# Per-head RMS statistics of q and k in the second block's projection phase: token-major sums and inverses, transposed back through the TensorEngine

A Trainium2 kernel in raw Bass, reviewed for correctness before it was run.

## The reference

~~~python
import math
import jax, jax.numpy as jnp
from jax import lax
import numpy as np
D_MODEL = 1024
BATCH = 1
SEQ = 2048
DEPTH = 2
N_A_LAYERS = DEPTH // 2
N_B_LAYERS = DEPTH - N_A_LAYERS
CONV_WIDTH = 3
N_HEADS = 8
HEAD_DIM = 64
ATT_WIDTH = N_HEADS * HEAD_DIM
Q_BLOCK = 128
RMS_EPS = 1e-6
def _rmsnorm(x, g):
    xf = x.astype(jnp.float32)
    y = xf * lax.rsqrt(jnp.mean(xf * xf, axis=-1, keepdims=True) + RMS_EPS)
    return (y * g.astype(jnp.float32)).astype(x.dtype)
def _causal_depthwise_conv(u, w):
    return lax.conv_general_dilated(
        u, w[:, None, :].astype(u.dtype),
        window_strides=(1,),
        padding=[(CONV_WIDTH - 1, 0)],
        dimension_numbers=("NWC", "WIO", "NWC"),
        feature_group_count=u.shape[-1])
def _short_conv_mixer(h, w_in, w_conv, w_out):
    u = h @ w_in
    b_gate, c_gate, xin, g = jnp.split(u, 4, axis=-1)
    y = b_gate * _causal_depthwise_conv(c_gate * xin, w_conv)
    return (y * jax.nn.silu(g)) @ w_out
def _stick_breaking_attention(q, k, v):
    seq = q.shape[2]
    n_blocks = seq // Q_BLOCK
    scale = HEAD_DIM ** -0.5
    qf = q.astype(jnp.float32)
    kf = k.astype(jnp.float32)
    vf = v.astype(jnp.float32)
    outs = []
    for blk in range(n_blocks):
        q0 = blk * Q_BLOCK
        kl = q0 + Q_BLOCK
        qb = qf[:, :, q0:kl]
        z = jnp.einsum("bhqd,bhkd->bhqk", qb, kf[:, :, :kl]) * scale
        q_pos = q0 + jnp.arange(Q_BLOCK)
        mask = jnp.arange(kl)[None, :] < q_pos[:, None]
        log_one_minus = jnp.where(mask, jax.nn.log_sigmoid(-z), 0.0)
        rev = lax.cumsum(log_one_minus, axis=3, reverse=True)
        weights = jnp.exp(jnp.where(mask, z + rev, -jnp.inf))
        outs.append(jnp.einsum("bhqk,bhkd->bhqd", weights, vf[:, :, :kl]))
    o = jnp.concatenate(outs, axis=2)
    return o.astype(q.dtype)
def first_inputs(seed: int = 0) -> dict:
    key = jax.random.key(seed)
    ks = jax.random.split(key, 12)
    D = D_MODEL
    s = D ** -0.5
    f32 = jnp.float32
    return {
        "x": jax.random.normal(ks[0], (BATCH, SEQ, D), f32),
        "norm_a": 1.0 + 0.02 * jax.random.normal(ks[1], (N_A_LAYERS, D), f32),
        "w_in_a": s * jax.random.normal(ks[2], (N_A_LAYERS, D, 4 * D), f32),
        "conv_a": (CONV_WIDTH ** -0.5) * jax.random.normal(ks[3], (N_A_LAYERS, CONV_WIDTH, D), f32),
        "w_out_a": s * jax.random.normal(ks[4], (N_A_LAYERS, D, D), f32),
        "norm_kv": 1.0 + 0.02 * jax.random.normal(ks[5], (D,), f32),
        "w_kv": s * jax.random.normal(ks[6], (D, 2 * ATT_WIDTH), f32),
        "norm_b": 1.0 + 0.02 * jax.random.normal(ks[7], (N_B_LAYERS, D), f32),
        "w_in_b": s * jax.random.normal(ks[8], (N_B_LAYERS, D, 2 * ATT_WIDTH), f32),
        "w_out_b": (ATT_WIDTH ** -0.5) * jax.random.normal(ks[9], (N_B_LAYERS, ATT_WIDTH, D), f32),
        "norm_f": 1.0 + 0.02 * jax.random.normal(ks[10], (D,), f32),
    }
def first_block(x, norm_a, w_in_a, conv_a, w_out_a, norm_kv, w_kv, norm_b, w_in_b, w_out_b, norm_f):
    bsz, seq, _ = x.shape
    k = v = None
    for layer in range(DEPTH):
        if layer < N_A_LAYERS:
            i = layer
            h = _rmsnorm(x, norm_a[i])
            x = x + _short_conv_mixer(h, w_in_a[i], conv_a[i], w_out_a[i])
            if layer == N_A_LAYERS - 1:
                kv = _rmsnorm(x, norm_kv) @ w_kv
                k, v = jnp.split(kv, 2, axis=-1)
                k = k.reshape(bsz, seq, N_HEADS, HEAD_DIM).transpose(0, 2, 1, 3)
                v = v.reshape(bsz, seq, N_HEADS, HEAD_DIM).transpose(0, 2, 1, 3)
        else:
            j = layer - N_A_LAYERS
            h = _rmsnorm(x, norm_b[j])
            q, g = jnp.split(h @ w_in_b[j], 2, axis=-1)
            q = q.reshape(bsz, seq, N_HEADS, HEAD_DIM).transpose(0, 2, 1, 3)
            o = _stick_breaking_attention(q, k, v)
            o = o.transpose(0, 2, 1, 3).reshape(bsz, seq, ATT_WIDTH)
            x = x + (o * jax.nn.silu(g)) @ w_out_b[j]
    return _rmsnorm(x, norm_f)
DEPTH_2 = 1
D_MIX = 1024
POOL_WINDOWS = (2, 4, 8, 16)
POOL_WIDTH = 512
POOL_GROUP = POOL_WIDTH // len(POOL_WINDOWS)
N_KV_HEADS = 2
ATTN_WIDTH = N_HEADS * HEAD_DIM
KV_WIDTH = N_KV_HEADS * HEAD_DIM
N_IDX_HEADS = 8
IDX_DIM = 64
TOPK_MAX = 256
ROPE_THETA = 10000.0
EPS = 1e-6
SPLITS = (POOL_WIDTH, POOL_WIDTH, ATTN_WIDTH, KV_WIDTH, KV_WIDTH, ATTN_WIDTH,
          N_IDX_HEADS * IDX_DIM, IDX_DIM, N_IDX_HEADS)
D_IN_PROJ = 2888
def rms_norm(x, w):
    xf = x.astype(jnp.float32)
    y = xf * lax.rsqrt(jnp.mean(xf * xf, axis=-1, keepdims=True) + EPS)
    return (y * w.astype(jnp.float32)).astype(x.dtype)
def rope(x, pos):
    d = x.shape[-1]
    half = d // 2
    freqs = ROPE_THETA ** (-jnp.arange(half, dtype=jnp.float32) / half)
    ang = pos.astype(jnp.float32)[:, None] * freqs[None, :]
    cos = jnp.cos(ang)[None, :, None, :]
    sin = jnp.sin(ang)[None, :, None, :]
    xf = x.astype(jnp.float32)
    x1, x2 = xf[..., :half], xf[..., half:]
    out = jnp.concatenate([x1 * cos - x2 * sin, x2 * cos + x1 * sin], axis=-1)
    return out.astype(x.dtype)
def pool_mixer(u, w_pool, pool_scale):
    B, S, _ = u.shape
    ug = u.reshape(B, S, len(POOL_WINDOWS), POOL_GROUP).astype(jnp.float32)
    cs = jnp.cumsum(ug, axis=1)
    n_avail = jnp.arange(1, S + 1)
    means = []
    for g, w in enumerate(POOL_WINDOWS):
        csg = cs[:, :, g]
        lag = jnp.pad(csg, ((0, 0), (w, 0), (0, 0)))[:, :S]
        cnt = jnp.minimum(n_avail, w).astype(jnp.float32)[None, :, None]
        means.append((csg - lag) / cnt)
    pooled = jnp.stack(means, axis=2) - ug
    mixed = jnp.einsum('bsgc,gcd->bsgd', pooled, w_pool.astype(jnp.float32))
    mixed = mixed.reshape(B, S, POOL_WIDTH) * pool_scale.astype(jnp.float32)
    return mixed.astype(u.dtype)
def dsa_attention(q, k, v, q_idx, k_idx, w_idx):
    B, S = q.shape[0], q.shape[1]
    nb = S // Q_BLOCK
    k_top = min(TOPK_MAX, S // 4)
    grp = N_HEADS // N_KV_HEADS
    key_pos = jnp.arange(S)
    kf_idx = k_idx.astype(jnp.float32)
    def to_blocks(a):
        return jnp.moveaxis(a.reshape(B, nb, Q_BLOCK, *a.shape[2:]), 1, 0)
    def one_block(args):
        blk, qb, qib, wb = args
        q_pos = blk * Q_BLOCK + jnp.arange(Q_BLOCK)
        logits = jnp.einsum('bqhd,bsd->bqhs', qib.astype(jnp.float32), kf_idx) * (IDX_DIM ** -0.5)
        score = jnp.einsum('bqhs,bqh->bqs', jax.nn.relu(logits),
                           wb.astype(jnp.float32)) * (N_IDX_HEADS ** -0.5)
        causal = key_pos[None, :] <= q_pos[:, None]
        score = jnp.where(causal[None], score, -jnp.inf)
        _, sel = lax.top_k(score, k_top)
        valid = sel <= q_pos[None, :, None]
        k_sel = jax.vmap(lambda kk, ii: kk[ii])(k, sel)
        v_sel = jax.vmap(lambda vv, ii: vv[ii])(v, sel)
        qg = qb.reshape(B, Q_BLOCK, N_KV_HEADS, grp, HEAD_DIM).astype(jnp.float32)
        s = jnp.einsum('bqhgd,bqkhd->bqhgk', qg, k_sel.astype(jnp.float32)) * (HEAD_DIM ** -0.5)
        s = jnp.where(valid[:, :, None, None, :], s, -jnp.inf)
        p = jax.nn.softmax(s, axis=-1)
        o = jnp.einsum('bqhgk,bqkhd->bqhgd', p, v_sel.astype(jnp.float32))
        return o.reshape(B, Q_BLOCK, ATTN_WIDTH).astype(q.dtype)
    out = lax.map(one_block, (jnp.arange(nb), to_blocks(q), to_blocks(q_idx), to_blocks(w_idx)))
    return jnp.moveaxis(out, 0, 1).reshape(B, S, ATTN_WIDTH)
def second_inputs(seed: int = 0) -> dict:
    key = jax.random.key(seed)
    ks = jax.random.split(key, 12)
    f32 = jnp.float32
    x = jax.random.normal(ks[0], (BATCH, SEQ, D_MODEL), f32)
    c = jax.random.normal(ks[1], (BATCH, D_MODEL), f32)
    norm_w = 1.0 + 0.1 * jax.random.normal(ks[2], (DEPTH_2, D_MODEL), f32)
    w_ada = jax.random.normal(ks[3], (DEPTH_2, D_MODEL, 3 * D_MODEL), f32) * D_MODEL ** -0.5
    b_ada = 0.01 * jax.random.normal(ks[4], (DEPTH_2, 3 * D_MODEL), f32)
    w_in = jax.random.normal(ks[5], (DEPTH_2, D_MODEL, D_IN_PROJ), f32) * D_MODEL ** -0.5
    q_norm_w = 1.0 + 0.1 * jax.random.normal(ks[6], (DEPTH_2, HEAD_DIM), f32)
    k_norm_w = 1.0 + 0.1 * jax.random.normal(ks[7], (DEPTH_2, HEAD_DIM), f32)
    w_pool = jax.random.normal(ks[8], (DEPTH_2, len(POOL_WINDOWS), POOL_GROUP, POOL_GROUP), f32) * POOL_GROUP ** -0.5
    pool_scale = 1.0 + 0.1 * jax.random.normal(ks[9], (DEPTH_2, POOL_WIDTH), f32)
    w_out = jax.random.normal(ks[10], (DEPTH_2, D_MIX, D_MODEL), f32) * D_MIX ** -0.5
    return {"x": x, "c": c, "norm_w": norm_w, "w_ada": w_ada, "b_ada": b_ada,
            "w_in": w_in, "q_norm_w": q_norm_w, "k_norm_w": k_norm_w,
            "w_pool": w_pool, "pool_scale": pool_scale, "w_out": w_out}
def second_block(x, c, norm_w, w_ada, b_ada, w_in, q_norm_w, k_norm_w, w_pool, pool_scale, w_out):
    B, S, _ = x.shape
    pos = jnp.arange(S)
    split_points = [int(p) for p in np.cumsum(SPLITS)[:-1]]
    for l in range(DEPTH_2):
        mod = jnp.einsum('bd,de->be', jax.nn.silu(c), w_ada[l]) + b_ada[l]
        shift, scale, gate = jnp.split(mod, 3, axis=-1)
        h = rms_norm(x, norm_w[l]) * (1.0 + scale[:, None, :]) + shift[:, None, :]
        proj = jnp.einsum('bsd,de->bse', h, w_in[l])
        u_pool, g_pool, q, k, v, g_attn, qi, ki, wi = jnp.split(proj, split_points, axis=-1)
        pool_out = pool_mixer(u_pool, w_pool[l], pool_scale[l]) * jax.nn.silu(g_pool)
        q = rope(rms_norm(q.reshape(B, S, N_HEADS, HEAD_DIM), q_norm_w[l]), pos)
        k = rope(rms_norm(k.reshape(B, S, N_KV_HEADS, HEAD_DIM), k_norm_w[l]), pos)
        v = v.reshape(B, S, N_KV_HEADS, HEAD_DIM)
        qi = rope(qi.reshape(B, S, N_IDX_HEADS, IDX_DIM), pos)
        ki = rope(ki[:, :, None, :], pos)[:, :, 0, :]
        attn_out = dsa_attention(q, k, v, qi, ki, wi) * jax.nn.silu(g_attn)
        y = jnp.einsum('bse,ed->bsd', jnp.concatenate([pool_out, attn_out], axis=-1), w_out[l])
        x = x + gate[:, None, :] * y
    return x
def setup_inputs(seed=0):
    out = dict(first_inputs(seed))
    for name, value in second_inputs(seed + 1).items():
        if name != "x":
            out[name + "_2"] = value
    return out
def reference(
    x, norm_a, w_in_a, conv_a, w_out_a, norm_kv, w_kv, norm_b, w_in_b, w_out_b, norm_f, c_2,
    norm_w_2, w_ada_2, b_ada_2, w_in_2, q_norm_w_2, k_norm_w_2, w_pool_2, pool_scale_2, w_out_2,
):
    x = first_block(
        x, norm_a, w_in_a, conv_a, w_out_a, norm_kv, w_kv, norm_b, w_in_b, w_out_b, norm_f,
    )
    return second_block(
        x, c_2, norm_w_2, w_ada_2, b_ada_2, w_in_2, q_norm_w_2, k_norm_w_2, w_pool_2,
        pool_scale_2, w_out_2,
    )
_drawn_inputs = setup_inputs
def setup_inputs(seed=0):
    import zlib
    import numpy as np
    out = dict(_drawn_inputs(seed))
    spreads = {}
    factors = {'norm_kv': 6.591, 'norm_b': 6.823, 'b_ada_2': 5.373, 'q_norm_w_2': 8.0, 'k_norm_w_2': 8.0}
    for name, (base, spread) in spreads.items():
        noise = np.random.default_rng([zlib.crc32(name.encode()), seed]).standard_normal(out[name].shape)
        drawn = base * np.exp(spread * noise) if base else spread * noise
        out[name] = __import__('jax').numpy.asarray(drawn.astype(out[name].dtype))
    for name, factor in factors.items():
        out[name] = (out[name] * factor).astype(out[name].dtype)
    return out
~~~

## The kernel before

This version passed the check below.

Parts that the change does not touch are left out, as marked.

~~~python
import math
import concourse.bass as bass
import numpy as np
from concourse import mybir
from contextlib import ExitStack, contextmanager
F32 = mybir.dt.float32
F32R = mybir.dt.float32r
ALU = mybir.AluOpType
ACT = mybir.ActivationFunctionType
P = 128
SEQ, DM = 2048, 1024
TILES = SEQ // P
KC = DM // P
NT = SEQ // 512
EPS = 1e-6
class Alloc:
    def __init__(self, nc, ctx, side="left"):
        self.nc, self.ctx, self.side = nc, ctx, side
    def sb(self, name, shape, dt=F32):
        return self.ctx.enter_context(self.nc.sbuf_tensor("s_" + name, shape, dt, side=self.side))
    def ps(self, name, shape, dt=F32):
        return self.ctx.enter_context(self.nc.psum_tensor("p_" + name, shape, dt))
def split_pass_list(w_hi, w_lo, a_hi, a_lo):
    return ((w_hi, a_hi), (w_hi, a_lo), (w_lo, a_hi))
HALF_SEQ = SEQ // 2
PART = HALF_SEQ // 2
KH = KC // 2
MULTS = 7
# ... lines 29 to 44 left out
PAIRED = ((1, 2), (3, 0))
def load_pair(eng, raw, landed, w_in_a, g):
    w_v = w_in_a.rearrange("(a k p) (b e n) -> b e a p k n", a=2, p=P, b=4, n=P)
    one, two = (w_v[b, g % (2 * KC) // 2] for b in PAIRED[g % 2])
    M = Strassen
    for slot, of in ((M.A11_B11, one[0]), (M.A21, two[0]), (M.A22_T4, two[1]), (M.A12_B21, one[1])):
        eng.dma_start(raw[:, slot], of).then_inc(landed, 16)
def phase_mixer(nc, sem, x, norm_a, w_in_a, conv_a, w_out_a, ident, xt_hi, xt_lo, early_raw, late_raw, x_late, y_t, y_out, space, landed, split, next_product, acc, pt, rows):
    M = Strassen
    GROUPS = 2 * KC * 2
    END = GROUPS - 1
    LAG = 3
    LAST = GROUPS // 2 - 1
    PAIRS = TILES // 4
    UNIT = P // 2
    UNITS = HALF_SEQ // P
    UNIT_AT = (1, 2, 4, 6, 8, 9, 10, 12)
    BY_HALVES = 3
    FIRST_HI = (M.A11_B11, M.A12_B21, M.A22_T4, M.S2_T2, M.S1_T1, M.S3_T3, M.S4_B22)
# ... lines 64 to 537 left out
def out_a_space(nc, at_hi, at_lo):
    SLOT = 4 * KH * PART
# ... lines 540 to 544 left out
def make_factors(nc, dve, slot, done, before, b12):
    M = Strassen
# ... lines 547 to 552 left out
class ProjectSpace:
    def __init__(self, nc, sem, at_hi):
        KB = 1024
        S, UNIT = 8 * KB, P // 2
# ... lines 557 to 580 left out
    def load_weights(self, sp, weights, g):
        M = Strassen
# ... lines 583 to 586 left out
    def scale_weights(self, nc, act, g, half):
        M = Strassen
# ... lines 589 to 595 left out
    def add_up(self, nc, dve, g, n):
        M = Strassen
# ... lines 598 to 629 left out
ROWS = [half * TILES // 2 + i + side * TILES // 4 for half in range(2) for i in range(TILES // 4) for side in range(2)]
# ... lines 631 to 637 left out
def phase_out_a(nc, sem, x, y_t, y_stored, ident, space, landed, split, product, acc, pt, x1, h_late, proj, weights, norms):
    DEEP = 2
    M = Strassen
    UNIT = P // 2
    RESIDENT = TILES // 4
    PAIRS = TILES // 2
    EARLY = 3
# ... lines 645 to 825 left out
def phase_project(nc, sem, proj, acc, pt, weights, h_late, out_t, c_in, w_ada, b_ada, mod_row, next_space):
    M = Strassen
    GROUPS = 2 * KC * 2 // 2
    EACH = GROUPS // 2
    LAST, END = EACH - 1, GROUPS - 1
    GATES = 6
    LAG = 4
    EARLY = 3
    MOD = 3 * DM // 2
    STEPS = 2 * KC
    SUM_AT = 13
# ... lines 837 to 840 left out
    with ExitStack() as ctx:
# ... lines 842 to 845 left out
        PAIRS = TILES // 4
# ... lines 847 to 1054 left out
class SecondOutSpace:
    AC = 4
    DEEP = 4
    EARLY = 2
# ... lines 1059 to 1104 left out
HD = 64
HEADS = 8
CHUNK = 512
class FirstHeads:
# ... lines 1109 to 1115 left out
    def load_first(self, sp, kvqg_t, stored, product, before):
        M = Strassen
# ... lines 1118 to 1131 left out
def phase_stick(nc, sem, kvqg_t, o_t, ident, loaded, space, w_out_b, x1, mod_row, norm_w, head_norms):
    SCALE = HD ** -0.5
    PAIRS = HEADS // 2
    PIECE = CHUNK
    PIECES = SEQ // PIECE
    DEEP = 3
    units = [(pair, qb, at, n) for pair in range(PAIRS) for qb in range(TILES) for at, n in chunks_of(qb)]
    U = len(units)
    EACH = U // PAIRS
# ... lines 1141 to 1436 left out
def phase_out_b(nc, sem, space, x1, o_t, kvqg_t, norm_f, ident, xf, xt_hi, xt_lo, xt_raw, next_w, next_ps):
    AC, D, EARLY = space.AC, space.DEEP, space.EARLY
    PIECE_TILES = 4
    with ExitStack() as ctx:
# ... lines 1441 to 1458 left out
        STEPS = TILES + 4
# ... lines 1460 to 1490 left out
        def _(pool):
            nc.gpsimd.memset(eps, EPS).then_inc(ready, 1)
        @block.scalar
        def _(act):
# ... lines 1495 to 1499 left out
            def squares(t):
                j = t % 2
                act.wait_ge(added, t + 1)
                if t >= 2:
                    act.wait_ge(scaled, t - 1)
                nc.scalar.activation(junk[:], space.x_of(t), ACT.Square, accum_out=ss[:, j, 0:1]).then_inc(squared, 1)
                act.wait_ge(squared, 2 * t + 1)
                nc.scalar.activation(root[:, j, 0:1], ss[:, j, 0:1], ACT.Sqrt, bias=eps, scale=1.0 / DM).then_inc(rooted1, 1)
                act.wait_ge(weighted, t + 1)
                nc.scalar.activation(junk[:], y[:, j], ACT.Square, accum_out=ss[:, j, 1:2]).then_inc(squared, 1)
            def second_root(t):
                j = t % 2
                act.wait_ge(averaged, t + 1)
                nc.scalar.activation(root[:, j, 1:2], mean, ACT.Sqrt, bias=eps, scale=r1[:, j:j + 1]).then_inc(rooted2, 1)
            def shift(t):
                cols = slice(t * P, t * P + P)
                act.wait_ge(transposed, t + 1)
                for k in range(KC):
                    nc.scalar.activation(xt_raw[:, k, cols], pt[t % 2][:, k], ACT.Identity, scale=scale_col[:, k:k + 1], bias=shift_col[:, k:k + 1]).then_inc(shifted, 1)
                act.wait_ge(shifted, KC * (t + 1))
                nc.scalar.activation(xt_hi[:, :, cols], xt_raw[:, :, cols], ACT.Copy).then_inc(hi_done, 1)
            for i in range(STEPS):
                if i == TILES - 1:
# ... lines 1523 to 1534 left out
        def _(dve):
# ... lines 1536 to 1544 left out
            def first_inverse(t):
                j = t % 2
                dve.wait_ge(rooted1, t + 1)
                nc.vector.reciprocal(r1[:, j:j + 1], root[:, j, 0:1]).then_inc(inverted1, 1)
                dve.wait_ge(inverted1, t + 1)
                dve.wait_ge(squared, 2 * t + 2)
                nc.vector.tensor_scalar(mean, ss[:, j, 1:2], r1[:, j:j + 1], 1.0 / DM, ALU.mult, ALU.mult).then_inc(averaged, 1)
            def norm(t):
                nc.vector.tensor_scalar(space.x_of(t), y[:, t % 2], r1[:, t % 2:t % 2 + 1], None, ALU.mult).then_inc(normed, 1)
            def second_inverse(t):
                j = t % 2
                dve.wait_ge(rooted2, t + 1)
                nc.vector.reciprocal(r2, root[:, j, 1:2]).then_inc(inverted2, 1)
                dve.wait_ge(inverted2, t + 1)
                dve.wait_ge(normed, t + 1)
                nc.vector.tensor_scalar(y[:, j], y[:, j], r1[:, j:j + 1], r2, ALU.mult, ALU.mult).then_inc(scaled, 1)
            def lo(t):
                cols = slice(t * P, t * P + P)
                dve.wait_ge(hi_done, t + 1)
                nc.vector.tensor_tensor(xt_lo[:, :, cols], xt_raw[:, :, cols], xt_hi[:, :, cols].bitcast(F32), ALU.subtract).then_inc(lo_done, 1)
            dve.wait_ge(norm_in, 16)
            for i in range(STEPS):
# ... lines 1567 to 1618 left out
POOL = 512
WINDOWS = (2, 4, 8, 16)
HALO = max(WINDOWS)
IDX_HEADS = 8
TOP = 256
KV_HEADS = 2
ROW_U, ROW_GP, ROW_Q, ROW_K, ROW_V, ROW_GA, ROW_QI, ROW_KI, ROW_WI = (int(r) for r in np.cumsum([0, 512, 512, 512, 128, 128, 512, 512, 64]))
D_PROJ = ROW_WI + IDX_HEADS
ROT_Q, ROT_K, ROT_QI, ROT_KI, ROT_ROWS = 0, 512, 640, 1152, 1216
ORDER = [0, 1, 4, 6, 8, 10, 12, 14, 15, 13, 11, 9, 7, 5, 3, 2]
FIRST_SELECTING = next(b for b in range(TILES) if P * (ORDER[b] + 1) > TOP)
KEY_PIECES = {"index": ((0, 1024), (1024, 1536), (1536, 2048)), "attend": ((0, 256), (256, 1024), (1024, 1536), (1536, 2048))}
class AttentionSpace:
    def __init__(self, nc, sem):
        self.nc, self.sem = nc, sem
    def before_rotation(self, right):
        KB = 1024
# ... lines 1636 to 1650 left out
    def before_selection(self, left):
# ... lines 1652 to 1676 left out
        self.out_w_hi_done, self.out_w_lo_done, self.out_gated, self.out_m_hi_done, self.out_m_lo_done = (self.sem("oc_" + of) for of in (
            "w_hi", "w_lo", "gated", "m_hi", "m_lo"))
def load_queries(sp, to, landed, b, first, rot_hi, rot_lo):
    for half, of in enumerate((rot_hi, rot_lo)):
        rows = of[first:first + 512, :].rearrange("(h d) (t n) -> t d h n", d=HD, n=P)
        sp.dma_start(to[half * HD:half * HD + HD, b % 2].bitcast(F32), rows[ORDER[b]]).then_inc(landed[b % 2], 16)
def load_keys(sp, space, kind, piece, rot_hi, rot_lo):
    cols = slice(*KEY_PIECES[kind][piece])
    of = [(ROT_KI, space.ki_hi, space.ki_lo)] if kind == "index" else [(ROT_K + HD * g, space.k_hi[:, g], space.k_lo[:, g]) for g in range(KV_HEADS)]
    landed = (space.ki_in if kind == "index" else space.k_in)[piece]
    for row, hi, lo in of:
        for half in range(2):
            rows = slice(half * HD, half * HD + HD)
            sp.dma_start(hi[rows, cols].bitcast(F32), rot_hi[row:row + HD, cols]).then_inc(landed, 16)
            sp.dma_start(lo[rows, cols].bitcast(F32), rot_lo[row:row + HD, cols]).then_inc(landed, 16)
def phase_project_rotate(nc, sem, w_in, xt_hi, xt_lo, w_pool, pool_scale, cos_t, sin_t, inv_count, p_t, mix_t, rot_hi, rot_lo, space, first, first_ps):
    HALF = SEQ // 2
    WIDTHS = len(WINDOWS)
    TAIL = D_PROJ - ROW_KI
    order = []
    for n in range(4):
        order += [("norm", ROW_Q + P * n, P, 0), ("plain", ROW_GP + P * n, P, None)]
    order += [("norm", ROW_K, P, 1), ("plain", ROW_V, P, None)]
    for n in range(4):
        order += [("pool", ROW_U + P * n, P, n), ("turn", ROW_QI + P * n, P, None)]
# ... lines 1702 to 1705 left out
    B = len(order)
# ... lines 1707 to 1726 left out
    with ExitStack() as ctx:
        al = Alloc(nc, ctx)
        raw, w_hi, w_lo = first.next_raw, first.next_hi, [first.next_lo, al.sb("pr_w_lo1", [P, KC, P], F32R)]
        stage = al.sb("pr_stage", [P, 2, SEQ])
        cos, sin, work, wide, w_mix = space.cos, space.sin, space.work, space.wide, space.w_mix
        rot = al.sb("pr_rot", [P, SEQ], F32R)
        al.sb("pr_kept", [P, (first.next_end - nc.sbuf_base) // 4])
        scale = al.sb("pr_scale", [P, WIDTHS])
        inv = al.sb("pr_inv", [P, WIDTHS, HALO])
        norms, norms_s = first.norms, first.norms_s
        eps = al.sb("pr_eps", [P, 1])
        ones = al.sb("pr_ones", [P, P])
        ps = [first_ps, al.ps("pr_ps1", [P, SEQ])]
        w_loaded, hi_done, lo_done = first.next_in, first.next_hi_done, first.next_lo_done
        product, left = sem("pr_product"), sem("pr_left")
        const_in, ones_ready, done, xs_in = sem("pr_const_in"), sem("pr_ones_ready"), sem("pr_chain"), sem("pr_xs_in")
        squared, summed, rooted = sem("pr_squared"), sem("pr_summed"), sem("pr_rooted")
        posted, mixed, blended = sem("pr_posted"), sem("pr_mixed"), sem("pr_blended")
        out_done = [sem(f"pr_out{j}") for j in range(2)]
        rot_hi_done, rot_lo_done = sem("pr_rot_hi"), sem("pr_rot_lo")
        for b in range(B):
            stored[b % 2] += len(outputs(b))
            outs_of[b] = stored[b % 2]
        N_CONST = 16 * 5
        block = ctx.enter_context(nc.Block())
        def q_scale(b):
            return -HD ** -0.5 if order[b][1] < ROW_K else 1.0
        def wide_free(eng, b):
            before = [c for c in range(b) if c in norms_of or c in pools_of]
            if before and before[-1] in norms_of:
                eng.wait_ge(posted, posts[before[-1]] + 1)
            elif before:
                eng.wait_ge(mixed, pools_of[before[-1]] + 1)
        @block.sync
        def _(sp):
            def load(b):
                _, first, cols, _ = order[b]
                sp.wait_ge(lo_done, b)
                sp.dma_start(raw[:, :, 0:cols], w_in[:, first:first + cols].rearrange("(k p) n -> p k n", p=P)).then_inc(w_loaded, 16)
            def load_swapped(b):
                sp.wait_ge(left, b + 1)
                if posts[b]:
                    sp.wait_ge(posted, posts[b])
                for to in range(0, turned_rows[b], 32):
                    sp.dma_start(work[to:to + 32, :, 0:HALF],
                                 stage[to ^ 32:(to ^ 32) + 32, b % 2].rearrange("p (c n) -> p c n", c=2)).then_inc(xs_in, 16)
            load(1)
            sp.dma_start(cos[:], cos_t).then_inc(const_in, 16)
            sp.dma_start(sin[:], sin_t).then_inc(const_in, 16)
            sp.dma_start(inv[:], inv_count.partition_broadcast(P)).then_inc(const_in, 16)
            sp.dma_start(w_mix[:], w_pool.rearrange("g c d -> c g d")).then_inc(const_in, 16)
            load(2)
            with nc.allow_non_contiguous_dma(reason="a few vectors, once"):
                sp.dma_start(scale[:], pool_scale.rearrange("(g p) -> p g", p=P)).then_inc(const_in, 16)
            for b in range(B):
                if b and b + 2 < B:
# ... lines 1783 to 1785 left out
            last_turned = max(turned_rows)
            sp.wait_ge(posted, posts[last_turned] + 1)
            sp.wait_ge(mixed, WIDTHS)
            for b in range(last_turned - 1, last_turned + 1):
                sp.wait_ge(out_done[b % 2], 16 * outs_of[b])
            for j in range(2):
                sp.dma_start(space.wi_raw[j][:], p_t[ROW_WI:ROW_WI + IDX_HEADS, j * HALF:j * HALF + HALF]).then_inc(space.wi_in, 16)
            load_queries(sp, space.qi_two, space.qi_in, FIRST_SELECTING, ROT_QI, rot_hi, rot_lo)
            load_keys(sp, space, "index", 0, rot_hi, rot_lo)
            load_queries(sp, space.q_two, space.q_in, 0, ROT_Q, rot_hi, rot_lo)
            for g in range(KV_HEADS):
                for half in range(2):
                    for n, of in enumerate((rot_hi, rot_lo)):
                        sp.dma_start(space.k_first[half * HD:half * HD + HD, n, g].bitcast(F32), of[ROT_K + HD * g:ROT_K + HD * g + HD, 0:P]).then_inc(space.k_first_in, 16)
            load_queries(sp, space.qi_two, space.qi_in, FIRST_SELECTING + 1, ROT_QI, rot_hi, rot_lo)
            load_queries(sp, space.q_two, space.q_in, 1, ROT_Q, rot_hi, rot_lo)
        @block.gpsimd
        def _(pool):
            nc.gpsimd.memset(eps[:], EPS).then_inc(ones_ready, 1)
            nc.gpsimd.memset(ones[:], 0.0).then_inc(ones_ready, 1)
            pool.wait_ge(ones_ready, 2)
            for h in range(2):
                nc.gpsimd.memset(ones[h * HD:h * HD + HD, h * HD:h * HD + HD], 1.0).then_inc(ones_ready, 1)
            for b in range(B):
                if b in pools_of:
                    pool.wait_ge(blended, pools_of[b] + 1)
                elif b in posts:
                    pool.wait_ge(rot_lo_done, turned_blocks[b] + 1)
                pool.wait_ge(left, b + 1)
                for src, dst in outputs(b):
                    nc.gpsimd.dma_start(dst, src).then_inc(out_done[b % 2], 16)
            for j in range(2):
                pool.wait_ge(out_done[j], 16 * stored[j])
        @block.scalar
        def _(act):
# ... lines 1821 to 1827 left out
            def leave(b):
# ... lines 1829 to 1832 left out
                gate = order[b][1] in gates
                nc.scalar.activation(stage[0:cols, b % 2], ps[b % 2][0:cols], ACT.Silu if gate else ACT.Copy).then_inc(left, 1)
                if b in norms_of:
                    wide_free(act, b)
                    act.wait_ge(left, b + 1)
                    nc.scalar.activation(wide[:], stage[:, b % 2], ACT.Square).then_inc(squared, 1)
            def behind(b):
                if b in norms_of:
                    act.wait_ge(summed, norms_of[b] + 1)
                    nc.scalar.activation(wide[:], ps[b % 2][:], ACT.Sqrt, bias=eps[:], scale=1.0 / HD).then_inc(rooted, 1)
                if b in pools_of:
                    g = order[b][3]
                    act.wait_ge(const_in, N_CONST)
                    act.wait_ge(mixed, pools_of[b] + 1)
                    nc.scalar.activation(stage[:, b % 2], ps[b % 2][:], ACT.Copy, scale=scale[:, g:g + 1]).then_inc(blended, 1)
            def take_high(b):
                rows, n = turned_rows[b], turned_blocks[b]
                act.wait_ge(posted, posts[b] + 1)
                if n:
                    before = list(turned_rows)[n - 1]
                    act.wait_ge(out_done[before % 2], 16 * outs_of[before])
                nc.scalar.activation(rot[0:rows], stage[0:rows, b % 2], ACT.Copy, scale=q_scale(b)).then_inc(rot_hi_done, 1)
            act.wait_ge(ones_ready, 4)
            for b in range(B):
                if b - 2 in turned_rows:
# ... lines 1858 to 1868 left out
        def _(dve):
            count = [0]
            def then(ins):
                count[0] += 1
                ins.then_inc(done, 1)
                dve.wait_ge(done, count[0])
            def split(b):
                cols = order[b][2]
                dve.wait_ge(hi_done, b + 1)
                nc.vector.tensor_tensor(w_lo[b % 2][:, :, 0:cols], raw[:, :, 0:cols], w_hi[b % 2][:, :, 0:cols].bitcast(F32), ALU.subtract).then_inc(lo_done, 1)
            def rotate(b):
                kind, _, _, norm = order[b]
                rows = turned_rows[b]
                def halves(t):
                    return t.rearrange("p (c n) -> p c n", c=2)
                a, s, r = halves(stage[0:rows, b % 2]), work[0:rows, :, 0:HALF], halves(wide[0:rows])
                c_v, s_v = halves(cos[0:rows]), halves(sin[0:rows])
                dve.wait_ge(left, b + 1)
                dve.wait_ge(xs_in, 16 * loads_of[b])
                if kind == "turn":
                    nc.vector.tensor_tensor(s, s, s_v, ALU.mult).then_inc(done, 1)
                    nc.vector.tensor_tensor(a, a, c_v, ALU.mult).then_inc(done, 1)
                    count[0] += 2
                    dve.wait_ge(done, count[0])
                    nc.vector.tensor_tensor(a, a, s, ALU.add).then_inc(posted, 1)
                    return
                dve.wait_ge(first.norms_in, 16 * 16)
                dve.wait_ge(squared, norms_of[b] + 1)
                for c in range(2):
                    nc.vector.scalar_tensor_tensor(s[:, c], s[:, c], norms_s[:, norm:norm + 1], s_v[:, c], ALU.mult, ALU.mult).then_inc(done, 1)
                    nc.vector.scalar_tensor_tensor(a[:, c], a[:, c], norms[:, norm:norm + 1], c_v[:, c], ALU.mult, ALU.mult).then_inc(done, 1)
                dve.wait_ge(rooted, norms_of[b] + 1)
                nc.vector.reciprocal(wide[:], wide[:]).then_inc(done, 1)
                count[0] += 5
                dve.wait_ge(done, count[0])
                then(nc.vector.tensor_tensor(a, a, s, ALU.add))
                nc.vector.tensor_tensor(a, a, r, ALU.mult).then_inc(posted, 1)
            def pool(b):
                g = order[b][3]
                w = WINDOWS[g]
                u = stage[:, b % 2]
                dve.wait_ge(left, b + 1)
                dve.wait_ge(posted, posts[b])
                wide_free(dve, b)
                for c in range(2):
                    at = c * HALF
# ... lines 1915 to 1935 left out
                    else:
                        ins.then_inc(posted, 1)
            def take_low(b):
                rows, n = turned_rows[b], turned_blocks[b]
                low = stage[0:rows, b % 2]
                dve.wait_ge(rot_hi_done, n + 1)
                nc.vector.scalar_tensor_tensor(low.bitcast(F32R), low, q_scale(b), rot[0:rows].bitcast(F32), ALU.mult, ALU.subtract).then_inc(rot_lo_done, 1)
            for b in range(B + 1):
                if b + 1 < B:
# ... lines 1945 to 1948 left out
                    take_low(b - 2)
                if b - 1 in pools_of:
                    pool(b - 1)
                elif b - 1 in posts:
                    rotate(b - 1)
        @block.tensor
        def _(pe):
            def sum_squares(b):
                pe.wait_ge(squared, norms_of[b] + 1)
                for t in range(NT):
                    ins = nc.tensor.matmul(ps[b % 2][:, t * 512:t * 512 + 512], ones[:], wide[:, t * 512:t * 512 + 512], start=True, stop=True)
                ins.then_inc(summed, 1)
            def pool_mix(b):
                pe.wait_ge(posted, posts[b] + 1)
                for t in range(NT):
                    ins = nc.tensor.matmul(ps[b % 2][:, t * 512:t * 512 + 512], w_mix[:, order[b][3], :], wide[:, t * 512:t * 512 + 512], start=True, stop=True)
                ins.then_inc(mixed, 1)
            for b in range(B):
                cols = order[b][2]
                pe.wait_ge(lo_done, b + 1)
                if b >= 2:
                    pe.wait_ge(left, b - 1)
                if b - 2 in norms_of:
                    pe.wait_ge(rooted, norms_of[b - 2] + 1)
                if b - 2 in pools_of:
                    pe.wait_ge(blended, pools_of[b - 2] + 1)
                for k in range(KC):
                    if k == 3 and b - 1 in norms_of:
                        if b == 1:
                            pe.wait_ge(ones_ready, 4)
                        sum_squares(b - 1)
                    for m, (w, a) in enumerate(split_pass_list(w_hi, w_lo, xt_hi, xt_lo)):
                        for t in range(NT - 1 if b == 0 else 0, NT):
                            ins = nc.tensor.matmul(ps[b % 2][0:cols, t * 512:(t + 1) * 512], w[b % 2][:, k, 0:cols], a[:, k, t * 512:(t + 1) * 512],
                                                   start=(k == 0 and m == 0), stop=(k == KC - 1 and m == 2))
                ins.then_inc(product, 1)
                if b - 1 in pools_of:
                    pool_mix(b - 1)
def normal_point(share):
    low, high = -8.0, 8.0
    for _ in range(60):
# ... lines 1990 to 1992 left out
def phase_select_attend(nc, sem, p_t, rot_hi, rot_lo, bit_int, bit_val, half_powers, rank_row, inverse_t, mix_t, ident, space, w_out):
    GROUP, WIDE = 512, 1024
    FAR = 1e30
    LOWEST = -3e38
    SMALL = 2.0 ** -40
    BITS = 31
    COUNTS = 8
    ON_ACT = COUNTS // 2
    OVER = 2.0 * SEQ
    EIGHT = 8
    SAMPLE = 4
    BEST = 2 * EIGHT
    PAIRS = HEADS // 2
    SLOTS = TILES * PAIRS
    CHUNKS = SEQ // GROUP
    P_DEEP, R_DEEP, DEEP, BANKS = 3, 3, 3, 4
    PAD, MARK = 1.25, -1.0
    AHEAD = 3
    LEAD = 1.6
# ... lines 2012 to 2015 left out
    LAST = TILES - 1
# ... lines 2017 to 2049 left out
    U = len(units)
# ... lines 2051 to 2091 left out
    with ExitStack() as ctx:
# ... lines 2093 to 2164 left out
        def _(sp):
# ... lines 2166 to 2173 left out
            def bring_inverse(qb):
                sp.wait_ge(inverted, qb + 1)
                with nc.allow_non_contiguous_dma(reason="one value of each query and head"):
                    sp.dma_start(inverse_t.rearrange("h q -> q h"), inverse[:]).then_inc(inverse_out, 16)
# ... lines 2178 to 2180 left out
                for side in range(2):
                    sp.dma_start(spread[side * HD:side * HD + HD], inverse_t.rearrange("(c s) q -> s c q", s=2)[side].partition_broadcast(HD)).then_inc(spread_in, 16)
            def load_values(chunk):
                if chunk >= 2:
                    sp.wait_ge(v_turned, chunk - 1)
                sp.dma_start(v_raw[:, chunk % 2], p_t[ROW_V:ROW_V + P, chunk * GROUP:chunk * GROUP + GROUP]).then_inc(v_in[chunk % 2], 16)
            def load_weights(k):
                sp.wait_ge(turned, 2 * unit_of[PAIRS * 12 - 1, len(parts(11)) - 1] + 2)
# ... lines 2189 to 2212 left out
        def _(pool):
# ... lines 2214 to 2246 left out
            def start_search(b):
                i, j = place_of(b), b % 2
                pool.wait_ge(squared, i + 1)
                own = score[:, b % AHEAD, keys(b) - P:keys(b)]
                nc.gpsimd.affine_select(out=own, in_=own, compare_op=ALU.is_ge, fill=LOWEST, base=0,
# ... lines 2252 to 2266 left out
            def find_rank(b):
# ... lines 2268 to 2276 left out
                if i:
                    pool.wait_ge(masked, masks[b - 1, 0, 0] + 1)
                nc.gpsimd.tensor_copy(reported[:], summed[:]).then_inc(selected, 1)
            def keep_causal(b):
                pool.wait_ge(bias_set, place_of(b) + 1)
# ... lines 2282 to 2303 left out
        def _(act):
            nc.scalar.preload_act_table_set("natural_log_exp_and_others")
            def raise_e(qb, h):
                s, side = qb * PAIRS + h // 2, h % 2
                act.wait_ge(masked, masks[qb, h, len(parts(qb)) - 1] + 1)
                if qb >= 2:
                    act.wait_ge(inverted, qb - 1)
                row = arg[:, s % DEEP, side, 0:keys(qb)]
                nc.scalar.activation(row, row, ACT.Exp, scale=-1.0, bias=low_top[:, s % DEEP, side, len(parts(qb)) - 1:len(parts(qb))],
# ... lines 2313 to 2333 left out
            def square(b):
                n, i = keys(b), place_of(b)
                act.wait_ge(meant, i + 1)
                if i:
                    act.wait_ge(guessed, i)
                nc.scalar.activation(junk_a[:, 0:n], score[:, b % AHEAD, 0:n], ACT.Square, bias=minus_mean[:], accum_out=squares[:]).then_inc(squared, 1)
                act.wait_ge(squared, i + 1)
                nc.scalar.activation(log_var[:], squares[:], ACT.Ln, bias=tiny_var[:], scale=1.0 / n / SMALL / SMALL).then_inc(sd_ready, 1)
                act.wait_ge(sd_ready, 2 * i + 1)
                nc.scalar.activation(sd[:], log_var[:], ACT.Exp, scale=0.5).then_inc(sd_ready, 1)
            def count_signs(b, k):
                n, i, j = keys(b), place_of(b), b % 2
# ... lines 2346 to 2349 left out
                else:
                    act.wait_ge(causal, i + 1)
                    act.wait_ge(guessed, i + 1)
                    if i >= 2:
                        act.wait_ge(lacking, i - 1)
                nc.scalar.activation(junk_a[:, 0:n], score[:, b % AHEAD, 0:n], ACT.Sign, scale=-1.0, bias=at, accum_out=c).then_inc(signed, 1)
                act.wait_ge(signed, ON_ACT * i + k + 1)
                nc.scalar.activation(go_a[:], c, ACT.Sign, scale=-1.0, bias=even[:, b:b + 1]).then_inc(turned_up, 1)
                act.wait_ge(turned_up, done + 1)
                nc.scalar.activation(guess[:, j, k + 1:k + 2], go_a[:], ACT.Identity, scale=width[:, j, k + 1:k + 2], bias=at).then_inc(turned_up, 1)
            def leave_values(chunk):
                act.wait_ge(v_turned, chunk + 1)
# ... lines 2362 to 2406 left out
        def _(dve):
# ... lines 2408 to 2485 left out
            def set_bias(b):
                i, n = place_of(b), keys(b)
                dve.wait_ge(sorted_out, 6 * i + 6)
                if b >= 2:
                    dve.wait_ge(masked, masks[b - 2, HEADS - 1, len(parts(b - 2)) - 1] + 1)
                nc.vector.tensor_scalar(bias[:, b % 2, 0:n], place[:, 0:n], MARK / 2, FAR, ALU.is_ge, ALU.mult).then_inc(bias_set, 1)
            def search(qb):
                n = keys(qb)
# ... lines 2494 to 2503 left out
                with dve.Fori(0, BITS) as i:
                    nc.vector.tensor_scalar(cand[:], pref[:], bit_i[:, bass.ds(i, 1)], flip[:, 0:1], ALU.bitwise_or, ALU.bitwise_xor).then_inc(searched, 1)
                    dve.wait_ge(searched, i * 4 + (before + 1))
                    nc.vector.tensor_scalar(ge, s, cand[:].bitcast(F32), None, ALU.is_ge, ALU.add, accum_out=tally[:, 0:1]).then_inc(searched, 1)
                    dve.wait_ge(searched, i * 4 + (before + 2))
                    nc.vector.tensor_scalar(kept[:], tally[:, 0:1], float(TOP), bit_f[:, bass.ds(i, 1)], ALU.is_ge, ALU.mult).then_inc(searched, 1)
                    dve.wait_ge(searched, i * 4 + (before + 3))
                    nc.vector.tensor_tensor(pref[:], pref[:], kept[:], ALU.bitwise_or).then_inc(searched, 1)
                    dve.wait_ge(searched, i * 4 + (before + 4))
                done[0] = before + 4 * BITS
                then(nc.vector.tensor_tensor(thr[:], pref[:], flip[:], ALU.bitwise_xor))
# ... lines 2515 to 2539 left out
            def invert(qb):
                dve.wait_ge(raised, HEADS * (qb + 1))
                if qb:
                    dve.wait_ge(inverse_out, 16 * qb)
                nc.vector.reciprocal(inverse[:], total[:, qb % 2]).then_inc(inverted, 1)
            def divide(qb):
                dve.wait_ge(weighed, unit_of[PAIRS * (qb + 1) - 1, len(parts(qb)) - 1] + 1)
                dve.wait_ge(spread_in, 32 * (qb + 1))
                if qb >= 2:
                    dve.wait_ge(o_out[qb % 2], 16 * (qb // 2))
                nc.vector.tensor_tensor(o_sb[:, qb % 2].rearrange("p c n -> p (c n)"), o_ps[qb % 2][:], spread[:].rearrange("p c n -> p (c n)"), ALU.mult).then_inc(divided, 1)
            def split_weights(k):
                dve.wait_ge(space.out_w_hi_done, k + 1)
# ... lines 2553 to 2603 left out
        def _(pe):
# ... lines 2605 to 2692 left out
            weigh(U - 1)
def gated_rows(mix_t, p_t):
    return [of.rearrange("(k p) (t n) -> t p k n", p=P, n=P) for of in (mix_t, p_t[ROW_GP:ROW_GP + 512, :], p_t[ROW_GA:ROW_GA + 512, :])]
def phase_out_2(nc, sem, space, xf, mix_t, p_t, inverse_t, gate_row, out):
    DEEP = 2
    HALF = KC // 2
    EARLY = 2
    LAST = TILES - 1
    with ExitStack() as ctx:
# ... lines 2702 to 2719 left out
        def _(sp):
# ... lines 2721 to 2724 left out
            for side in range(2):
                sp.dma_start(space.spread[side * HD:side * HD + HD], inverse_t.rearrange("(c s) q -> s c q", s=2)[side].partition_broadcast(HD)).then_inc(spread_in, 16)
            for j in range(DEEP):
                sp.dma_start(xin[:, j], x_v[j]).then_inc(x_in[j], 16)
# ... lines 2729 to 2732 left out
            for t in range(TILES):
                j = t % DEEP
                if t + DEEP < TILES:
                    sp.wait_ge(m_lo_done, t + 1)
                    sp.dma_start(m_raw[:, j], m_v[t + DEEP]).then_inc(m_in[j], 16)
                    sp.dma_start(g_raw[:, j, 0:HALF], gp_v[t + DEEP]).then_inc(m_in[j], 16)
                    sp.dma_start(g_raw[:, j, HALF:], ga_v[t + DEEP]).then_inc(m_in[j], 16)
                if t < LAST:
                    sp.wait_ge(added, t + 1)
# ... lines 2742 to 2761 left out
        def _(dve):
# ... lines 2763 to 2782 left out
            nc.vector.tensor_tensor(space.o_sb[:, LAST % 2].rearrange("p c n -> p (c n)"), space.o_ps[LAST % 2][:],
                                    space.spread[:].rearrange("p c n -> p (c n)"), ALU.mult).then_inc(divided, 1)
            dve.wait_ge(gate_in, 16)
            for t in range(LAST):
# ... lines 2787 to 2813 left out
def program(nc, a):
    def dram(name, shape):
        return nc.dram_tensor(name, shape, F32, kind="Internal").ap()
# ... lines 2817 to 2819 left out
    rot_hi, rot_lo = [nc.dram_tensor(f"d_rot_{part}", [ROT_ROWS, SEQ], F32, kind="Internal").ap() for part in ("hi", "lo")]
# ... lines 2821 to 2823 left out
    def semaphores():
        taken = []
        def sem(name):
            taken.append(nc.alloc_semaphore(name=name))
# ... lines 2828 to 2830 left out
        nc.all_engine_barrier()
    def halves(ctx, name):
        al = Alloc(nc, ctx)
        return al.sb(name + "_hi", [P, KC, SEQ], F32R), al.sb(name + "_lo", [P, KC, SEQ], F32R)
    with ExitStack() as ctx, semaphores() as seam:
# ... lines 2836 to 2855 left out
        with ExitStack() as third, semaphores() as between:
            space = AttentionSpace(nc, between)
            with ExitStack() as inner, semaphores() as sem:
                with ExitStack() as second:
                    out_space = SecondOutSpace(nc, sem, Alloc(nc, second, "right"))
                    phase_stick(nc, sem, kvqg_t, o_t, ident, first_heads, out_space, a["w_out_b"][0], x1, mod_row, a["norm_w_2"][0],
                                [a["q_norm_w_2"][0], a["k_norm_w_2"][0]])
                    at_lo = nc.sbuf_base + KC * SEQ * 4
                    xt = halves(inner, "h_2")
                    xt_raw = nc.alloc_sbuf_tensor_at("s_h_2_raw", [P, KC, SEQ], F32, offset=at_lo)
                    first_ps = Alloc(nc, inner).ps("pr_ps0", [P, SEQ])
                    phase_out_b(nc, sem, out_space, x1, o_t, kvqg_t, a["norm_f"], ident, xf, *xt, xt_raw, a["w_in_2"][0][:, ROW_Q:ROW_Q + P], first_ps)
                space.before_rotation(Alloc(nc, third, "right"))
                phase_project_rotate(nc, sem, a["w_in_2"][0], *xt, a["w_pool_2"][0], a["pool_scale_2"][0],
                                     a["cos_t"], a["sin_t"], a["inv_count"], p_t, mix_t, rot_hi, rot_lo, space, out_space, first_ps)
            space.before_selection(Alloc(nc, third))
            with semaphores() as sem:
                phase_select_attend(nc, sem, p_t, rot_hi, rot_lo, a["bit_int"], a["bit_val"], a["half_powers"], a["rank_row"], inverse_t, mix_t, ident,
                                    space, a["w_out_2"][0])
            with semaphores() as sem:
                phase_out_2(nc, sem, space, xf, mix_t, p_t, inverse_t, mod_row[2 * DM:], a["out"][0])
INPUTS = ("x", "norm_a", "w_in_a", "conv_a", "w_out_a", "norm_kv", "w_kv", "norm_b", "w_in_b", "w_out_b", "norm_f", "c_2",
          "norm_w_2", "w_ada_2", "b_ada_2", "w_in_2", "q_norm_w_2", "k_norm_w_2", "w_pool_2", "pool_scale_2", "w_out_2")
def shape_constants():
# ... lines 2880 to 2885 left out
    return {"cos_t": np.tile(cos, (4, 1)).astype(np.float32), "sin_t": np.concatenate([-sin, sin, -sin, sin]).astype(np.float32),
            "inv_count": (np.float32(1) / counts).astype(np.float32), "bit_int": bits, "bit_val": bits.astype(np.float32),
            "half_powers": (np.float32(0.5) ** np.arange(1, 9)).astype(np.float32), "rank_row": np.arange(1, 17, dtype=np.float32)}
def kernel(**inputs):
# ... lines 2890 to 2894 left out
    a = {name: nc.dram_tensor("in_" + name, v.shape, mybir.dt.from_np(v.dtype), kind="ExternalInput").ap() for name, v in arrays.items()}
    a["out"] = nc.dram_tensor("out", [1, SEQ, DM], F32, kind="ExternalOutput").ap()
# ... lines 2897 to 2900 left out
~~~

## The change

The projection phase normalises q and k per head. It used to broadcast the sums of squares over all 128 partitions, then take a square root and a reciprocal over [128, 2048]. The new form uses the squares as the stationary operand against a two-column head mask, so the sums come out token-major as [128, 16, 2] and the root and reciprocal touch only 32 columns. The VectorEngine then repeats each inverse over its head's 64 columns, the TensorEngine transposes the 16 tiles back into the block's own PSUM buffer, and the rotation multiplies by that PSUM operand. The two TensorEngine steps sit at k = 2 and k = 5 of the next block so that the chain between them overlaps its matmuls.

~~~diff
--- before.py
+++ after.py
@@ -1688,9 +1688,9 @@
         for half in range(2):
             rows = slice(half * HD, half * HD + HD)
             sp.dma_start(hi[rows, cols].bitcast(F32), rot_hi[row:row + HD, cols]).then_inc(landed, 16)
             sp.dma_start(lo[rows, cols].bitcast(F32), rot_lo[row:row + HD, cols]).then_inc(landed, 16)
-def phase_project_rotate(nc, sem, w_in, xt_hi, xt_lo, w_pool, pool_scale, cos_t, sin_t, inv_count, p_t, mix_t, rot_hi, rot_lo, space, first, first_ps):
+def phase_project_rotate(nc, sem, w_in, xt_hi, xt_lo, w_pool, pool_scale, cos_t, sin_t, inv_count, p_t, mix_t, rot_hi, rot_lo, ident, space, first, first_ps):
     HALF = SEQ // 2
     WIDTHS = len(WINDOWS)
     TAIL = D_PROJ - ROW_KI
     order = []
@@ -1734,14 +1734,15 @@
         scale = al.sb("pr_scale", [P, WIDTHS])
         inv = al.sb("pr_inv", [P, WIDTHS, HALO])
         norms, norms_s = first.norms, first.norms_s
         eps = al.sb("pr_eps", [P, 1])
-        ones = al.sb("pr_ones", [P, P])
+        of_head = al.sb("pr_of_head", [P, 2])
+        root, rinv = (al.sb("pr_" + of, [P, TILES, 2]) for of in ("root", "rinv"))
         ps = [first_ps, al.ps("pr_ps1", [P, SEQ])]
         w_loaded, hi_done, lo_done = first.next_in, first.next_hi_done, first.next_lo_done
         product, left = sem("pr_product"), sem("pr_left")
         const_in, ones_ready, done, xs_in = sem("pr_const_in"), sem("pr_ones_ready"), sem("pr_chain"), sem("pr_xs_in")
-        squared, summed, rooted = sem("pr_squared"), sem("pr_summed"), sem("pr_rooted")
+        squared, summed, rooted, rinv_done, inverted, spread = sem("pr_squared"), sem("pr_summed"), sem("pr_rooted"), sem("pr_rinv"), sem("pr_inverted"), sem("pr_spread")
         posted, mixed, blended = sem("pr_posted"), sem("pr_mixed"), sem("pr_blended")
         out_done = [sem(f"pr_out{j}") for j in range(2)]
         rot_hi_done, rot_lo_done = sem("pr_rot_hi"), sem("pr_rot_lo")
         for b in range(B):
@@ -1753,9 +1754,9 @@
             return -HD ** -0.5 if order[b][1] < ROW_K else 1.0
         def wide_free(eng, b):
             before = [c for c in range(b) if c in norms_of or c in pools_of]
             if before and before[-1] in norms_of:
-                eng.wait_ge(posted, posts[before[-1]] + 1)
+                eng.wait_ge(summed, norms_of[before[-1]] + 1)
             elif before:
                 eng.wait_ge(mixed, pools_of[before[-1]] + 1)
         @block.sync
         def _(sp):
@@ -1801,12 +1802,12 @@
             load_queries(sp, space.q_two, space.q_in, 1, ROT_Q, rot_hi, rot_lo)
         @block.gpsimd
         def _(pool):
             nc.gpsimd.memset(eps[:], EPS).then_inc(ones_ready, 1)
-            nc.gpsimd.memset(ones[:], 0.0).then_inc(ones_ready, 1)
+            nc.gpsimd.memset(of_head[:], 0.0).then_inc(ones_ready, 1)
             pool.wait_ge(ones_ready, 2)
             for h in range(2):
-                nc.gpsimd.memset(ones[h * HD:h * HD + HD, h * HD:h * HD + HD], 1.0).then_inc(ones_ready, 1)
+                nc.gpsimd.memset(of_head[h * HD:h * HD + HD, h:h + 1], 1.0).then_inc(ones_ready, 1)
             for b in range(B):
                 if b in pools_of:
                     pool.wait_ge(blended, pools_of[b] + 1)
                 elif b in posts:
@@ -1838,9 +1839,9 @@
                     nc.scalar.activation(wide[:], stage[:, b % 2], ACT.Square).then_inc(squared, 1)
             def behind(b):
                 if b in norms_of:
                     act.wait_ge(summed, norms_of[b] + 1)
-                    nc.scalar.activation(wide[:], ps[b % 2][:], ACT.Sqrt, bias=eps[:], scale=1.0 / HD).then_inc(rooted, 1)
+                    nc.scalar.activation(root[:].rearrange("p t h -> p (t h)"), ps[b % 2][:, 0:2 * TILES], ACT.Sqrt, bias=eps[:], scale=1.0 / HD).then_inc(rooted, 1)
                 if b in pools_of:
                     g = order[b][3]
                     act.wait_ge(const_in, N_CONST)
                     act.wait_ge(mixed, pools_of[b] + 1)
@@ -1880,9 +1881,9 @@
                 kind, _, _, norm = order[b]
                 rows = turned_rows[b]
                 def halves(t):
                     return t.rearrange("p (c n) -> p c n", c=2)
-                a, s, r = halves(stage[0:rows, b % 2]), work[0:rows, :, 0:HALF], halves(wide[0:rows])
+                a, s, r = halves(stage[0:rows, b % 2]), work[0:rows, :, 0:HALF], halves(ps[b % 2][0:rows])
                 c_v, s_v = halves(cos[0:rows]), halves(sin[0:rows])
                 dve.wait_ge(left, b + 1)
                 dve.wait_ge(xs_in, 16 * loads_of[b])
                 if kind == "turn":
@@ -1897,12 +1898,15 @@
                 for c in range(2):
                     nc.vector.scalar_tensor_tensor(s[:, c], s[:, c], norms_s[:, norm:norm + 1], s_v[:, c], ALU.mult, ALU.mult).then_inc(done, 1)
                     nc.vector.scalar_tensor_tensor(a[:, c], a[:, c], norms[:, norm:norm + 1], c_v[:, c], ALU.mult, ALU.mult).then_inc(done, 1)
                 dve.wait_ge(rooted, norms_of[b] + 1)
-                nc.vector.reciprocal(wide[:], wide[:]).then_inc(done, 1)
-                count[0] += 5
+                nc.vector.reciprocal(rinv[:], root[:]).then_inc(rinv_done, 1)
+                dve.wait_ge(rinv_done, norms_of[b] + 1)
+                nc.vector.tensor_copy(wide[:].rearrange("p (t h d) -> p t h d", h=2, d=HD), rinv[:].unsqueeze(3).to_broadcast([P, TILES, 2, HD])).then_inc(inverted, 1)
+                count[0] += 4
                 dve.wait_ge(done, count[0])
                 then(nc.vector.tensor_tensor(a, a, s, ALU.add))
+                dve.wait_ge(spread, norms_of[b] + 1)
                 nc.vector.tensor_tensor(a, a, r, ALU.mult).then_inc(posted, 1)
             def pool(b):
                 g = order[b][3]
                 w = WINDOWS[g]
@@ -1954,11 +1958,16 @@
         @block.tensor
         def _(pe):
             def sum_squares(b):
                 pe.wait_ge(squared, norms_of[b] + 1)
-                for t in range(NT):
-                    ins = nc.tensor.matmul(ps[b % 2][:, t * 512:t * 512 + 512], ones[:], wide[:, t * 512:t * 512 + 512], start=True, stop=True)
+                for t in range(TILES):
+                    ins = nc.tensor.matmul(ps[b % 2][:, 2 * t:2 * t + 2], wide[:, t * P:t * P + P], of_head[:], start=True, stop=True)
                 ins.then_inc(summed, 1)
+            def spread_back(b):
+                pe.wait_ge(inverted, norms_of[b] + 1)
+                for t in range(TILES):
+                    ins = nc.tensor.transpose(ps[b % 2][:, t * P:t * P + P], wide[:, t * P:t * P + P], ident[:])
+                ins.then_inc(spread, 1)
             def pool_mix(b):
                 pe.wait_ge(posted, posts[b] + 1)
                 for t in range(NT):
                     ins = nc.tensor.matmul(ps[b % 2][:, t * 512:t * 512 + 512], w_mix[:, order[b][3], :], wide[:, t * 512:t * 512 + 512], start=True, stop=True)
@@ -1968,16 +1977,18 @@
                 pe.wait_ge(lo_done, b + 1)
                 if b >= 2:
                     pe.wait_ge(left, b - 1)
                 if b - 2 in norms_of:
-                    pe.wait_ge(rooted, norms_of[b - 2] + 1)
+                    pe.wait_ge(posted, posts[b - 2] + 1)
                 if b - 2 in pools_of:
                     pe.wait_ge(blended, pools_of[b - 2] + 1)
                 for k in range(KC):
-                    if k == 3 and b - 1 in norms_of:
+                    if k == 2 and b - 1 in norms_of:
                         if b == 1:
                             pe.wait_ge(ones_ready, 4)
                         sum_squares(b - 1)
+                    if k == 5 and b - 1 in norms_of:
+                        spread_back(b - 1)
                     for m, (w, a) in enumerate(split_pass_list(w_hi, w_lo, xt_hi, xt_lo)):
                         for t in range(NT - 1 if b == 0 else 0, NT):
                             ins = nc.tensor.matmul(ps[b % 2][0:cols, t * 512:(t + 1) * 512], w[b % 2][:, k, 0:cols], a[:, k, t * 512:(t + 1) * 512],
                                                    start=(k == 0 and m == 0), stop=(k == KC - 1 and m == 2))
@@ -2866,9 +2877,9 @@
                     first_ps = Alloc(nc, inner).ps("pr_ps0", [P, SEQ])
                     phase_out_b(nc, sem, out_space, x1, o_t, kvqg_t, a["norm_f"], ident, xf, *xt, xt_raw, a["w_in_2"][0][:, ROW_Q:ROW_Q + P], first_ps)
                 space.before_rotation(Alloc(nc, third, "right"))
                 phase_project_rotate(nc, sem, a["w_in_2"][0], *xt, a["w_pool_2"][0], a["pool_scale_2"][0],
-                                     a["cos_t"], a["sin_t"], a["inv_count"], p_t, mix_t, rot_hi, rot_lo, space, out_space, first_ps)
+                                     a["cos_t"], a["sin_t"], a["inv_count"], p_t, mix_t, rot_hi, rot_lo, ident, space, out_space, first_ps)
             space.before_selection(Alloc(nc, third))
             with semaphores() as sem:
                 phase_select_attend(nc, sem, p_t, rot_hi, rot_lo, a["bit_int"], a["bit_val"], a["half_powers"], a["rank_row"], inverse_t, mix_t, ident,
                                     space, a["w_out_2"][0])
~~~

## The check

The check is the build for the chip, then a run in the instruction-level simulator with its race detector on. The run must end, and the outputs must be finite and agree with the reference within bounds. The ways it can end:

A. it passes
B. a data race: two accesses to the same memory (SBUF, PSUM or DRAM) that nothing orders, a PSUM bank conflict among them
C. a semaphore race: a wait that different increments can meet, or an increment or clear that is not ordered with a wait and can change what the wait sees
D. deadlock or hang: instructions wait on each other for ever, whether the build finds the cycle, the simulator stops, or the run times out
E. NaN or inf turns up in an output or on the way
F. wrong values: finite, but they differ from the reference by more than the check allows
G. a read of memory that was never written or still holds another tile's data, or an access out of bounds
H. the build refuses the kernel: no space, an operand or instruction that the hardware rules do not allow, or a check of the builder such as low-precision accumulation
I. the chip stops the program with an error

## The review, before the run

**Layout.** `matmul(ps[b % 2][:, 2 * t:2 * t + 2], wide[:, t * P:t * P + P], of_head[:])` gives token by head, because the stationary operand arrives already transposed. Columns 0 to 31 are all written before `Sqrt` reads `0:2 * TILES`. The copy puts `rinv[p, t, h]` at column t·128 + h·64 + d. Transposing each 128-column tile then yields channel by token, which is what `halves(ps[b % 2][0:rows])` expects.

**PSUM buffer `ps[b % 2]` (four banks), in order.**
- `leave(b)` reads it. The square waits on `left` and raises `squared`, which `sum_squares` waits on.
- `Sqrt` waits on `summed`.
- The transposes wait on `inverted`, which follows `rooted` on the VectorEngine.
- The final multiply waits on `spread`.
- Block b+2 overwrites only after `pe.wait_ge(posted, posts[b - 2] + 1)`. The old wait on `rooted` would have been too weak here, and it was changed.
- The neighbouring block accumulates in the other four banks, so no bank is shared.

Sixteen `start=True` matmuls in one bank clear each other's bits but not data (the Trainium skill, "PSUM — Partial Sum Buffer"). Nothing accumulates across them, so this is safe.

**`wide`, the most suspicious edit.** `wide_free` now waits only on `summed`, yet `wide` is later rewritten by the copy and read by the transposes.
- The next norm's square sits in `leave(b)`, which must wait for block b's product. `spread_back(b - 2)` was issued earlier on the same engine, in block b-1. That product therefore covers the transposes and, through `inverted`, the copy.
- For the first pool (b = 10, previous norm b = 8), the VectorEngine itself already waited on `spread` in `rotate(8)`.
- The copy's own overwrite follows `summed` → `rooted`.

All three cases are ordered.

**`root`, `rinv`.** The next `Sqrt` waits on `summed`. The TensorEngine raises that only after passing the earlier `inverted` wait, so the earlier reciprocal has finished. `rinv` has a self-wait through `rinv_done`, and its reuse follows `spread`.

**Counts.** The reciprocal no longer raises `done`, and `count[0]` moves from 5 to 4. `rinv_done`, `inverted` and `spread` rise once per norm and are waited at `norms_of[b] + 1`. `ones_ready` still reaches 4.

**Deadlock, the least trusted place.** Block b's product now depends on `rotate(b - 1)` reaching `inverted`, so on `behind(b - 1)`.
- The VectorEngine's trip b appears to run `split(b + 1)` and `take_low(b - 2)` first. The first needs the high part of b+1, hence only block b-1's product. The second needs `posted` of b-2.
- The swapped loads for b-1 need `left` of b-1, which follows block b-1's product, and `lo_done` and `posted` from earlier trips.
- The remaining condition is that the ScalarEngine runs `behind(b - 1)` and the weights' high part before `leave(b)`. Those loop lines are not shown.
- If `leave(b)` came first, the engines would wait on each other for ever. The old mid-block placement at k = 3 makes sense only when `behind` runs during the block, and the double-buffered weights need their high part early. The safe order is therefore by far the likelier.
- Norm blocks alternate with plain ones, so no two chains overlap.

**Build.** `of_head`, `root` and `rinv` need 264 bytes per partition against 512 for `ones`. Three more semaphores are needed, and the hidden total is a small risk. The copy has three free dimensions. The multiply has one PSUM input and one SBUF input, which is allowed. `wide` must be plain fp32, since it was multiplied against fp32 `ones`. `ident` is still live because the later attention phase uses it. Signature and call agree on its position.

**Numerics.** The root and reciprocal act on the same fp32 sums, `eps` keeps the root positive, and an fp32 transpose moves values. No uninitialised read appears.

Chances: A 85%, B 3%, C 1%, D 5%, E 1%, F 2%, G 1%, H 2%, I 0%.

Forecast: A

## The result

The version passed the check. It also gave the right result on a Trainium2 chip.

## Why

The run ended with no race reported, and the values agreed with the reference. No run with a part removed is shown, so the slips named below are read from the code and marked "not run".

**The PSUM buffer.** `ps[b % 2]` now holds three things in turn for a norm block.
- It holds the raw product, then the 32 columns of sums, then the transposed inverses, which are the operand of the last multiply.
- The chain `left`, `squared`, `summed`, `rooted`, `inverted`, `spread`, `posted` links each use to the next.
- The last link is `pe.wait_ge(posted, posts[b - 2] + 1)`. For b = 2 it asks for `posted` ≥ 1, which `rotate(0)` raises.
- Keeping the old wait on `rooted` would have let block 2's first matmuls overwrite the inverses before or during the multiply (not run).

**The scratch buffer `wide`.** After a norm, `wide_free` waits only on `summed`, which comes before the VectorEngine's copy into `wide`. The later uses are ordered by other lines.
- The next norm's square, at b = 2, follows the copy of block 2's product out of PSUM. The TensorEngine issued `spread_back(0)` in block 1, ahead of all of block 2, and completes matmuls in order.
- The transposes in turn waited on `inverted`, so the copy had finished as well.
- For the first pool, at b = 10, the VectorEngine had already passed `dve.wait_ge(spread, norms_of[b] + 1)` in `rotate(8)`.
- With norms in adjacent blocks, this argument would have to be made again.

**The wait inside a block.**
- In TensorEngine order, block b waits on `inverted` at k = 5 and raises `product` only after k = 7.
- The holder of `inverted` is `rotate(b - 1)` in VectorEngine trip b. It needs `rooted`, which the ScalarEngine raises in `behind(b - 1)`.
- Had the ScalarEngine placed `leave(b)`, which needs block b's product, ahead of `behind(b - 1)`, the three engines would have waited for ever.
- Both runs ended, so the ScalarEngine reaches `behind(b - 1)` first.

**Counts.**
- The reciprocal moved from `done` to `rinv_done`, and `count[0] += 5` became 4, matching the four `scalar_tensor_tensor` increments.
- Left at 5, the VectorEngine would have waited on itself for an increment that never comes (not run).
- `ones_ready` still totals 1 + 1 + 2 = 4.

**Same-engine read after write.** The copy reads `rinv` straight after the reciprocal writes it. `dve.wait_ge(rinv_done, norms_of[b] + 1)` stands between them. The Trainium skill, "VectorE: DVE Perf Modes", records that program order alone does not make such a read safe. Without the wait, stale inverses were possible (not run).

**The small buffers.** `root` is rewritten by the next `Sqrt` only after the next `summed`. The TensorEngine raises that after its earlier wait on `inverted`, which follows the read of `root`.

**Layout and overwriting.**
- Squares as the stationary operand put tokens on partitions. The copy places head h at columns 64h to 64h + 63 of each tile, and the transpose returns channels to partitions. A swapped `h` and `d` would have given finite wrong values (not run).
- The transposes carry no start argument. In the last three of the buffer's four banks they land where block b - 1's matmuls have left accumulation bits set; in the first bank the `start=True` matmuls of the sums have cleared the bits of all but the last two sum columns. Adding in those three banks would have mixed raw q and k into the inverses. The right values show that they overwrite.

**Not settled.** Neither run says how much time the change saves. The order on the ScalarEngine is inferred from the runs ending.

## On a chip

A simulator pass alone would leave open real engine timing. Here the version also gave the right result on a Trainium2 chip, so it did not spoil the run made; no count of repeats is shown.

## The review in hindsight

The forecast was right. The deciding step was the trace of `wide`: "That product therefore covers the transposes and, through `inverted`, the copy." It saw that the weakened wait in `wide_free` no longer protects the buffer by itself, and found the program-order link on the TensorEngine that does. The PSUM chain, the counts and the 264 against 512 bytes also check out.

The deadlock was correctly named as the least trusted place and reduced to one condition, `behind(b - 1)` and the weights' high part before `leave(b)`. The support offered for it was weaker than it sounds: "The old mid-block placement at k = 3 makes sense only when `behind` runs during the block". In the old code no wait inside block b depended on `behind(b - 1)`, so a later `behind` would not have closed a cycle through that block. The result, not that sentence, settles the order.

One point was left unexamined. The review cleared the sixteen `start=True` matmuls of accumulation trouble, but for the transposes said only that "an fp32 transpose moves values". The call has no start argument and, in three of the buffer's four banks, writes where block b - 1's matmuls left bits set, so overwriting needed its own check.

## What to carry to other kernels

When a wait is weakened, list every later access to the buffer and name the line that now orders each one; the protection may sit in another engine's program order, if that engine also completes those instructions in order, as the TensorEngine does its matmuls. When a wait moves into the middle of a producer's block, follow each engine in code order and make sure nothing upstream of that wait needs the block's own completion. When results return to a PSUM buffer that earlier matmuls filled, check that the new write overwrites, and that the next owner waits for the last reader.
